# A change to a kernel

A Trainium2 kernel in raw Bass. Each change is traced through the code before it is run; then its result is given, and at the end why.

## The inputs

From the reference program:

~~~python
D_MODEL = 1024
BATCH = 1
SEQ = 512
DEPTH = 1
HEAD_DIM = 64
GROUP_WIDTH = D_MODEL // 4
MIX_WIDTH = 4 * GROUP_WIDTH
N_GROUP_HEADS = GROUP_WIDTH // HEAD_DIM
SHORT_CONV_K = 3
DSWA_CONFIGS = ((128, 1), (512, 4), (2048, 16))
POOL_WINDOWS = (2, 4, 8, 16)
POOL_GROUP = GROUP_WIDTH // len(POOL_WINDOWS)
ROPE_THETA = 500000.0
ROPE_DIM = HEAD_DIM // 4
Q_BLOCK = 128
MEM_LEN = 256
XA_HEADS = 4
XA_HEAD_DIM = D_MODEL // XA_HEADS
D_FF = ((8 * D_MODEL // 3 + 127) // 128) * 128
FFN_CONV_K = 3
RMS_EPS = 1e-6
NEG_INF = -1e30
FORGET_BIAS_INIT = 3.0
N_IN = 3 * GROUP_WIDTH + 3 * GROUP_WIDTH + 3 * GROUP_WIDTH + N_GROUP_HEADS + GROUP_WIDTH
DEPTH_2 = 2
N_A = DEPTH_2 // 2
N_B = DEPTH_2 - N_A
CHUNK = 128
D_GATE = D_MODEL
N_GROUPS = 8
GROUP_DIM = D_GATE // N_GROUPS
N_HEADS = 8
V_DIM = 2 * HEAD_DIM
QK_WIDTH = N_HEADS * 2 * HEAD_DIM
V_WIDTH = N_HEADS * V_DIM
D_FF_2 = int(math.ceil(8 * D_MODEL / 3 / 256) * 256)
EPS = 1e-6
_drawn_inputs = setup_inputs
def setup_inputs(seed=0):
    out = dict(first_inputs(seed))
    for name, value in second_inputs(seed + 1).items():
        if name != "x":
            out[name + "_2"] = value
    return out
def setup_inputs(seed=0):
    import zlib
    import numpy as np
    out = dict(_drawn_inputs(seed))
    spreads = {}
    factors = {'b_forget': 64.0,
     'pool_scale': 5.366,
     'g_xa': 8.0,
     'g_mem': 8.0,
     'g_ffn': 3.279,
     'b_norm_2': 3.349,
     'b_lambda_2': 5.808,
     'b_subln_2': 3.457}
    for name, (base, spread) in spreads.items():
        noise = np.random.default_rng([zlib.crc32(name.encode()), seed]).standard_normal(out[name].shape)
        drawn = base * np.exp(spread * noise) if base else spread * noise
        out[name] = __import__('jax').numpy.asarray(drawn.astype(out[name].dtype))
    for name, factor in factors.items():
        out[name] = (out[name] * factor).astype(out[name].dtype)
    return out
~~~

## The kernel

This version passes the check below. Parts that the changes do not touch are left out, as marked.

~~~python
import math
from contextlib import ExitStack
import numpy as np
import concourse.bass as bass
from concourse import mybir
F32 = mybir.dt.float32
F32R = mybir.dt.float32r
I32 = mybir.dt.int32
ALU = mybir.AluOpType
ACT = mybir.ActivationFunctionType
AX = mybir.AxisListType
P = 128
D = 1024
S = 512
KC = D // P
M = 256
MB = M // P
TB = S // P
HD = 64
FF = 2816
FC = FF // P
G = D // 4
GC = G // P
N_FORGET = G // HD
# ... lines 25 to 27 left out
N_SPATIAL = 8
EPS = 1e-6
MASKED = 1e30
LINE = 128 // 4
FAR = 3.0e38
ROPE_DIM = HD // 4
# ... lines 34 to 37 left out
MIX_ITEMS = 2 * GC * 2 * TB
# ... lines 39 to 44 left out
BAND = S + S - P
# ... lines 46 to 72 left out
N_CONSTS = 0
# ... lines 74 to 83 left out
def bass_two_blocks(nc, weights, x_cols, mem_cols, positions, params, consts, dil_table, head_rows, alibi_table, head_picks,
                    pool_blocks, spatial, spatial_bias, lambdas, out):
    ctx = ExitStack()
    def sem(name):
        return ctx.enter_context(nc.semaphore(name))
    def stage(name, *signals):
        return {s: sem(f"{name}_{s}") for s in signals}
    def at(const, i=None, per=0):
        return const if i is None else const + i * per
# ... lines 93 to 99 left out
    with ctx:
        def sb(name, shape, dt=F32, where=ctx):
            return where.enter_context(nc.sbuf_tensor(name, shape, dt))
        x = sb("x", [P, KC, S])
        xg_hi = sb("xg_hi", [P, KC, S], F32R)
        xg_lo = sb("xg_lo", [P, KC, S], F32R)
        w_raw = sb("w_raw", [P, 2, D])
        w_hi = sb("w_hi", [P, 2, D], F32R)
        w_lo = sb("w_lo", [P, 2, D], F32R)
# ... lines 109 to 111 left out
        lam_dot = sb("lam_dot", [P, 2])
        lam_exp = sb("lam_exp", [P, 2])
# ... lines 114 to 116 left out
        con = sb("con", [P, N_CONSTS])
# ... lines 118 to 120 left out
        square_sum = sb("square_sum", [P, S])
        lam_in = sb("lam_in", [P, 4 * HD])
        s_ctx = ExitStack()
        mix = dict(hi=sb("mix_hi", [P, KC, S], F32R, s_ctx), lo=sb("mix_lo", [P, KC, S], F32R, s_ctx))
        kv_ctx = ExitStack()
        xa = dict(hi=mix["hi"], lo=mix["lo"], k=sb("xa_k", [P, KC, M], F32, kv_ctx), v=sb("xa_v", [P, MB, D], F32, kv_ctx))
        kv_ctx.close()
        rope = dict(
            pos=sb("pos", [P, S], I32, s_ctx), ang=sb("ang", [P, S], F32, s_ctx),
            turns=sb("turns", [P, S], F32, s_ctx), red=sb("red", [P, S], F32, s_ctx),
            cos=sb("cos", [P, S], F32, s_ctx), sin=sb("sin", [P, S], F32, s_ctx),
            prod=sb("rope_prod", [P, S], F32, s_ctx), heads=sb("heads", [P, N_FORGET * P], F32, s_ctx))
        m_ctx = ExitStack()
        mix.update(
            proj=sb("proj", [P, 17, S], F32, m_ctx), v=sb("mix_v", [P, TB, 2 * G], F32, m_ctx),
# ... lines 136 to 185 left out
        xa.update(q=sb("xa_q", [P, KC, S], F32, c_ctx))
# ... lines 187 to 194 left out
            gate=sb("gate", [P, S], F32, f_ctx), h=sb("hid", [P, S], F32, f_ctx))
        f_ctx.close()
        g_ctx = ExitStack()
        sg = dict(
            hi=sb("sg_hi", [P, KC, S], F32R, g_ctx), lo=sb("sg_lo", [P, KC, S], F32R, g_ctx),
            u=sb("sg_u", [P, KC, S], F32, g_ctx), v=sb("sg_v", [P, TB, D], F32, g_ctx),
            v_hi=sb("sg_v_hi", [P, TB, D], F32R, g_ctx), v_lo=sb("sg_v_lo", [P, TB, D], F32R, g_ctx),
            v_sum=sb("sg_v_sum", [P, TB, 2], F32, g_ctx), mean=sb("sg_mean", [P, TB], F32, g_ctx),
            v_sq=sb("sg_v_sq", [P, TB], F32, g_ctx), std=sb("sg_std", [P, TB], F32, g_ctx),
# ... lines 204 to 211 left out
        da = dict(v=sb("da_v", [P, TB, D], F32, d_ctx))
# ... lines 213 to 218 left out
            alibi=sb("alibi", [P, BAND], F32, d_ctx), bias=sb("da_bias", [P, 2, BAND], F32, d_ctx),
# ... lines 220 to 222 left out
        at3["second"] = sb("at3_second", [P, 2 * DIFF_SLOTS], F32, d_ctx)
# ... lines 224 to 243 left out
        ps = ctx.enter_context(nc.psum_tensor("ps", [P, 8, S], F32))
        ident = con[:, CAT["ident"]:CAT["ident"] + P]
        ones = con[:, CAT["ones"]:CAT["ones"] + P]
# ... lines 247 to 255 stand in the diff
        x_ready = sem("x_ready")
        xg_hi_ready = sem("xg_hi_ready")
        xg_ready = sem("xg_ready")
        sq_ready = sem("squares_ready")
        summed = sem("squares_summed")
        sums_ready = sem("square_sums_ready")
        rms_ready = sem("rms_ready")
        r_ready = sem("r_ready")
        rows_sums_ready = sem("row_square_sums_ready")
# ... lines 265 to 271 stand in the diff
        a1 = stage("at1", "staged_hi", "staged", "v_staged", "scores", "least", "exps", "inv", "probs", "turned", "pt_hi", "pt",
                   "pv", "out_hi", "bias", "bias_steps")
        a2 = stage("at2", "staged_hi", "staged", "v_staged", "scores", "least", "exps", "inv", "probs", "turned", "pt_hi", "pt",
                   "pv", "out_hi", "out")
# ... lines 276 to 282 stand in the diff
                      "gu": stage("gu", "scaled", "gated", "product", "hid_hi", "hid")}
        GATED = {"gu0": 0, "gu1": FC}
        a_in = stage("a_in", "scaled", "u", "v", "steps", "v_sq", "std", "normed", "v_hi", "v_lo",
                     "w", "w_hi", "w_lo", "first", "z_done", "z", "product", "hi", "ready")
        kv = stage("kv", "v", "qk", "xb_hi", "xb", "zero")
        proj_sums = sem("residual_sums")
        early = stage("early", "first", "added")
# ... lines 290 to 298 left out
        OPENING_BANKS = (0, 1, 4, 5, 6)
        OPENING = len(OPENING_BANKS)
        ROWS = {"mix": 0, "first": 1, "a": 2, "kv": 3}
        MIX_EARLY_BANKS = (3, 2, 4, 5, 4, 5, 4, 5)
        block = ctx.enter_context(nc.Block())
# ... lines 304 to 311 stand in the diff
            def rows(u):
                sp.wait_ge(w_ready, u - 1)
                sp.dma_start(w_raw[:, u % 2, :], weights[stored(u)]).then_inc(w_loaded[u % 2], 16)
# ... lines 315 to 341 left out
            done = 2
            for name, n in UNITS:
                if name in RESIDUALS or name in EARLY:
# ... lines 345 to 349 left out
                    done = FIRST[name] + n
            rows_of(done, N_UNITS)
            for c in range(KC):
                sp.wait_ge(finals["scaled"], c + 1)
                sp.dma_start(out[:, c, :], result[:, c, :]).then_inc(finals["stored"], 16)
            sp.wait_ge(finals["stored"], 16 * KC)
        @block.tensor
        def _(pe):
            def product(to, wh, wl, xh, xl, start, stop):
                nc.tensor.matmul(to, wh, xh, start=start, stop=False)
                nc.tensor.matmul(to, wh, xl, start=False, stop=False)
# ... lines 361 to 369 stand in the diff
                    mm = product(to, wh, wl, hi[:, k, :], lo[:, k, :], k == 0, k == KC - 1)
                mm.then_inc(used, 1)
            def square_sums(norm, bank, rows_bank=None, sums=square_sum):
                pe.wait_ge(summed, KC * (NORM[norm] + 1))
                nc.tensor.matmul(ps[:, bank, :], ones, sums[:], start=True, stop=True).then_inc(sums_ready, 1)
                if rows_bank is not None:
                    for b in range(TB):
                        mm = nc.tensor.matmul(ps[:, rows_bank, b:b + 1], sums[:, b * P:(b + 1) * P],
                                              ones[:, 0:1], start=True, stop=True)
                    mm.then_inc(rows_sums_ready, 1)
# ... lines 380 to 436 left out
            def hidden(name, norm, st, base):
# ... lines 438 to 444 left out
                panel(u0 + 3, None, ps[:, base + 1, :], xg_hi, xg_lo)
                with pe.Fori(1, FC - 1) as i:
# ... lines 447 to 458 stand in the diff
            with pe.Fori(0, 4) as i:
# ... lines 460 to 897 left out
        def _(act):
            def split(u, i=None):
                if u >= N_UNITS:
                    return
                act.wait_ge(w_loaded[u % 2], at(16 * (u // 2 + 1), i, 16))
                if u >= 2:
                    act.wait_ge(used, at(u - 1, i, 2))
                nc.scalar.activation(w_hi[:, u % 2, :], w_raw[:, u % 2, :], ACT.Copy).then_inc(w_hi_ready, 1)
# ... lines 906 to 918 left out
            def norm_rms(norm, bank=None, rows_bank=None):
# ... lines 920 to 935 left out
                if rows_bank is not None:
                    if ROWS[norm]:
                        act.wait_ge(rows_ready, ROWS[norm])
                    nc.scalar.activation(rms_rows[:], ps[:, rows_bank, 0:TB], ACT.Sqrt, bias=column("eps"),
                                         scale=1.0 / D).then_inc(rows_rms_ready, 1)
            def into_residual(name, n, norm, gain, done=0):
# ... lines 942 to 952 left out
                norm_input(norm, gain, gain is None, u0 + n - LAST + 2)
            act.wait_ge(small["steps"], 1)
            nc.scalar.activation(rope["win"][:, 0:16], rope["pad"][:, 0:16], ACT.Copy)
# ... lines 956 to 969 stand in the diff
                if c >= 2:
                    act.wait_ge(summed, c - 1)
# ... lines 972 to 975 left out
                    split(u0 + 3)
# ... lines 977 to 991 stand in the diff
            nc.scalar.activation(rope["sin"][:], rope["red"][:], ACT.Sin).then_inc(rot["trig"], 1)
            nc.scalar.activation(rope["cos"][:], rope["ang"][:], ACT.Sin).then_inc(rot["trig"], 1)
# ... lines 994 to 996 left out
            for c in range(GC):
                act.wait_ge(small["conv"], c + 1)
                nc.scalar.activation(mix["hi"][:, c, :], mix["proj"][:, 1 + c, :], ACT.Copy).then_inc(small["hi"], 1)
# ... lines 1000 to 1004 left out
            act.wait_ge(gate["turned"], 1)
            nc.scalar.activation(mix["nci"][:].rearrange("p b h -> p (b h)"), ps[:, 2, 0:TB * N_FORGET], ACT.Copy,
                                 scale=-1.0).then_inc(gate["rows"], 1)
            def gate_rows(h):
                if h == 0:
                    act.wait_ge(mix_ready, 4)
                act.wait_ge(gate["turned"], h + 2)
                nc.scalar.activation(mix["proj"][:, 1 + h, :], ps[:, 6 + h % 2, :], ACT.Copy).then_inc(gate["rows"], 1)
            act.wait_ge(summed, KC)
# ... lines 1014 to 1022 stand in the diff
            act.wait_ge(used, FIRST["w_in"] + 2 * KC + 5)
            def stage_part(g, name, src, scale):
                to = at1[f"{name}{g % 2}"].rearrange("p (a n) -> p a n", a=src.shape[1])
                return nc.scalar.activation(to, src, ACT.Copy, scale=scale).then_inc(a1["staged_hi"], 1)
# ... lines 1027 to 1037 left out
            def exp(t):
                act.wait_ge(a1["least"], t + 1)
                w = P * (t % 8 // 2 + 1)
                nc.scalar.activation(at1["e"][:, t % 3, 0:w], at1["e"][:, t % 3, 0:w], ACT.Exp, scale=-1.0,
                                     bias=at1["least"][:, t % 3:t % 3 + 1],
                                     accum_out=at1["sums"][:, t % 3:t % 3 + 1]).then_inc(a1["exps"], 1)
            def hi(t):
                act.wait_ge(a1["turned"], t + 1)
# ... lines 1046 to 1048 left out
                nc.scalar.activation(turned_probs(t)[0][:, 0:w], ps[:, 2 + t % 2, 0:w], ACT.Copy).then_inc(a1["pt_hi"], 1)
            def output(g):
                act.wait_ge(a1["pv"], 8 * (g + 1))
                for h in range(2):
                    rows = slice(HD * h, HD * h + HD)
# ... lines 1054 to 1060 stand in the diff
                nc.scalar.activation(memory["sq"][:, c % 2, :], mem_input(c), ACT.Square).then_inc(mem["sq"], 1)
            def memory_out(t):
                if t == 1:
                    act.wait_ge(mem["sums"], 1)
                    nc.scalar.activation(memory["rms_rows"][:], ps[:, 5, M:M + MB], ACT.Sqrt, bias=column("eps"),
                                         scale=1.0 / D).then_inc(mem["rms"], 1)
                if t == 2:
                    act.wait_ge(mem["sums"], 2)
                    nc.scalar.activation(memory["r_cols"][:], ps[:, 5, 0:M], ACT.Copy).then_inc(mem["rms"], 1)
                m = t // 2 - 1
                if t % 2 == 0 and 0 <= m < 2 * KC:
                    if m in (KC + 3, KC + 7):
                        h = (m - KC) // 4
                        act.wait_ge(mem["r"], 1)
                        for b in range(MB):
# ... lines 1076 to 1079 left out
                            nc.scalar.activation(xa["v"][:, b, h * S:(h + 1) * S], ps[:, 6 + b, :], ACT.Copy,
                                                 scale=memory["r_rows"][:, b:b + 1]).then_inc(mem["v_ready"], 1)
# ... lines 1082 to 1171 left out
            def conv_turn(i, first):
# ... lines 1173 to 1175 left out
                for s, (src, to) in enumerate(((ffn["ua"], ffn["ta"]), (ffn["ug"], ffn["tg"]))):
# ... lines 1177 to 1181 left out
                    nc.scalar.activation(to[:], src[:, 2:S + 2], ACT.Copy,
                                         scale=column("w_ffconv", at(2 * 2 * FC + s * FC, i, 1))).then_inc(st["tapped"], 1)
# ... lines 1184 to 1188 left out
            split(FIRST["down"] + 2)
            conv_gate(None, FC - 1)
# ... lines 1191 to 1198 stand in the diff
                k = KC * NORM["a"] + c
                act.wait_ge(summed, k - 1)
                nc.scalar.activation(squares[:, c % 2, :], x[:, c, :], ACT.Square, scale=column("g_first", c)).then_inc(sq_ready, 1)
# ... lines 1202 to 1208 left out
            for h in range(2):
# ... lines 1210 to 1217 left out
                for b in range(TB):
                    bank = ((2, 3, 4, 5), (6, 7, 0, 1))[h][b]
                    nc.scalar.activation(sg["v"][:, b, h * S:(h + 1) * S], ps[:, bank, :], ACT.Gelu_apprx_tanh,
                                         scale=r_rows[:, b:b + 1], accum_out=sg["v_sum"][:, b, h:h + 1]).then_inc(a_in["v"], 1)
# ... lines 1222 to 1253 left out
            def swiglu(name, norm, base):
                st, done = ffn_stages["gu"], GATED[name]
                split(FIRST[name] + 2)
                norm_rms(norm, (base + 2) % 8)
                def turn(i, first):
                    act.wait_ge(st["scaled"], at(2 * done + 1, i, 2))
                    nc.scalar.activation(ffn["gate"][:], ffn["tg"][:], ACT.Silu).then_inc(st["gated"], 1)
# ... lines 1261 to 1263 left out
                    act.wait_ge(st["product"], at(done + 1, i, 1))
                    nc.scalar.activation(ffn["hi"][:, bass.ds(at(0, i, 1), 1), :].rearrange("p a n -> p (a n)"), ffn["h"][:],
                                         ACT.Copy).then_inc(st["hid_hi"], 1)
                turn(None, True)
                with act.Fori(1, FC) as i:
# ... lines 1269 to 1275 stand in the diff
            norm_rms("kv", 6, 7)
            for h in range(2):
                for u in range(u0 + 4 * h + 2 * (h == 0), u0 + 4 * h + 4):
                    split(u + 2)
                    if h:
                        for c in range(2 * (u - u0 - 4), 2 * (u - u0 - 4) + 2):
                            nc.scalar.activation(da["xb_hi"][:, c, :], x[:, c, :], ACT.Copy,
                                                 scale=column("b_norm", c)).then_inc(kv["xb_hi"], 1)
                act.wait_ge(used, u0 + 4 * h + 4)
                act.wait_ge(rows_ready, ROWS["kv"] + 1)
                for b in range(TB):
                    bank = ((2, 3, 4, 5), (6, 7, 0, 1))[h][b]
                    nc.scalar.activation(da["v"][:, b, h * S:(h + 1) * S], ps[:, bank, :], ACT.Copy,
                                         scale=r_rows[:, b:b + 1]).then_inc(kv["v"], 1)
# ... lines 1290 to 1292 left out
            def diff_item(n):
# ... lines 1294 to 1301 left out
                def exp(n):
                    w = P * (n % TB + 1)
                    for h in range(2):
                        k = 2 * (n % DIFF_SLOTS) + h
                        act.wait_ge(a3["least"], 2 * n + h + 1)
                        nc.scalar.activation(at3["e"][:, k, 0:w], at3["e"][:, k, 0:w], ACT.Exp, scale=-1.0,
                                             bias=at3["least"][:, k:k + 1], accum_out=at3["sums"][:, k:k + 1]).then_inc(a3["exps"], 1)
                def second(n):
# ... lines 1310 to 1312 left out
                    nc.scalar.activation(at3["e"][:, k, 0:w], at3["e"][:, k, 0:w], ACT.Copy,
                                         scale=at3["second"][:, k:k + 1]).then_inc(a3["weighed"], 1)
# ... lines 1315 to 1321 left out
                if live(n - 1):
                    exp(n - 1)
                if live(n - 2):
                    second(n - 2)
                if panel_due(n):
# ... lines 1327 to 1338 stand in the diff
                    heads_hi(0)
                if n == 27:
# ... lines 1341 to 1381 left out
        def _(dve):
            def split(u, i=None):
                if u >= N_UNITS:
                    return
                dve.wait_ge(w_hi_ready, at(u + 1, i, 2))
                nc.vector.tensor_tensor(w_lo[:, u % 2, :], w_raw[:, u % 2, :], w_hi[:, u % 2, :].bitcast(F32),
                                        ALU.subtract).then_inc(w_ready, 1)
# ... lines 1389 to 1432 left out
            def early_sum(name, j, bank):
                if j % 2:
                    dve.wait_ge(used, FIRST[name] + j // 2 + 1)
                else:
                    dve.wait_ge(early["first"], FIRSTS[name] + j // 2 + 1)
                nc.vector.tensor_tensor(x[:, j, :], ps[:, bank, :], x[:, j, :], ALU.add).then_inc(early["added"], 1)
            for c in range(KC):
# ... lines 1440 to 1449 stand in the diff
                split(u)
            dve.wait_ge(loads["early"], 16 * N_EARLY)
            for h in range(2):
                a, b = (lam_in[:, (2 * h + k) * HD:(2 * h + k + 1) * HD] for k in range(2))
                nc.vector.tensor_tensor_reduce(a, a, b, 1.0, 0.0, ALU.mult, ALU.add, lam_dot[:, h:h + 1]).then_inc(lams["dots"], 1)
            nc.vector.tensor_tensor(par[:, AT["a_gain"]:AT["a_gain"] + KC], par[:, AT["g_first"]:AT["g_first"] + KC],
                                    par[:, AT["a_norm"]:AT["a_norm"] + KC], ALU.mult).then_inc(lams["dots"], 1)
            nc.vector.tensor_scalar(subln[:], column("b_subln"), 1.0 - LAMBDA_INIT, None, ALU.mult).then_inc(lams["dots"], 1)
# ... lines 1458 to 1475 left out
            step(nc.vector.tensor_scalar(turns, ang, 1.0 / TWO_PI, ROUNDER, ALU.mult, ALU.add), rot["steps"])
            step(nc.vector.tensor_scalar(turns, turns, -ROUNDER, None, ALU.add), rot["steps"])
            step(nc.vector.scalar_tensor_tensor(out=red, in0=turns, scalar=-TURN_1, in1=ang, op0=ALU.mult, op1=ALU.add), rot["steps"])
            input_panel(OPENING)
            for part in (TURN_2, TURN_3, TURN_4):
                step(nc.vector.scalar_tensor_tensor(out=red, in0=turns, scalar=-part, in1=red, op0=ALU.mult, op1=ALU.add), rot["steps"])
            step(nc.vector.tensor_scalar(red, red, PI_BELOW, -PI_BELOW, ALU.min, ALU.max), rot["steps"])
            step(nc.vector.scalar_tensor_tensor(out=ang, in0=red, scalar=-1.0, in1=red, op0=ALU.mult, op1=ALU.max), rot["steps"])
# ... lines 1484 to 1492 stand in the diff
                if p == 0:
                    step(nc.vector.tensor_scalar(g3, g2, 2.0, None, ALU.add), gate["steps"])
                    step(nc.vector.reciprocal(g1, g3), gate["steps"])
                if p == 1:
                    step(nc.vector.tensor_tensor(g3, g2, g1, ALU.mult), gate["steps"])
                    step(nc.vector.tensor_tensor(g4, g3, g3, ALU.mult), gate["steps"])
                if p == 2:
                    step(nc.vector.tensor_scalar(g1, g4, 1.0 / 15, None, ALU.mult), gate["steps"])
# ... lines 1501 to 1504 left out
                if p == 5:
                    step(nc.vector.scalar_tensor_tensor(out=g1, in0=g1, scalar=1.0, in1=g3, op0=ALU.add, op1=ALU.mult),
                         gate["steps"])
                    step(nc.vector.tensor_scalar(g2, mix["proj"][0:N_FORGET, 0, :], column("b_forget", 0, slice(0, N_FORGET)),
                                                 0.0, ALU.add, ALU.min), gate["steps"])
                if p == 6:
                    step(nc.vector.scalar_tensor_tensor(out=g2, in0=g1, scalar=-2.0, in1=g2, op0=ALU.mult, op1=ALU.add),
                         gate["steps"])
# ... lines 1513 to 1519 stand in the diff
                split(u0 + 11 + p)
# ... lines 1521 to 1536 left out
                nc.vector.tensor_tensor(mix["lo"][:, c, :], mix["proj"][:, 1 + c, :], mix["hi"][:, c, :].bitcast(F32),
                                        ALU.subtract).then_inc(mix_ready, 1)
            for c in range(GC):
                dve.wait_ge(small["hi"], GC + c + 1)
                nc.vector.scalar_tensor_tensor(out=mix["lo"][:, GC + c, :], in0=ps[:, c, :], scalar=column("pool_scale", c),
                                               in1=mix["hi"][:, GC + c, :].bitcast(F32), op0=ALU.mult,
                                               op1=ALU.subtract).then_inc(mix_ready, 1)
# ... lines 1544 to 1579 left out
            def probs(t):
                w = P * (t % 8 // 2 + 1)
                k = t % 3
                dve.wait_ge(a1["exps"], t + 1)
                nc.vector.reciprocal(at1["inv"][:, k:k + 1], at1["sums"][:, k:k + 1]).then_inc(a1["inv"], 1)
                dve.wait_ge(a1["inv"], t + 1)
                nc.vector.tensor_scalar(at1["e"][:, k, 0:w], at1["e"][:, k, 0:w], at1["inv"][:, k:k + 1], None,
                                        ALU.mult).then_inc(a1["probs"], 1)
# ... lines 1588 to 1597 left out
                    ins = nc.vector.tensor_tensor(mix["lo"][rows, 4 + g, :], ps[0:HD, 4 + h, :], mix["hi"][rows, 4 + g, :].bitcast(F32),
                                                  ALU.subtract)
# ... lines 1600 to 1623 left out
            for j in range(2):
                early_sum("w_out_early", j, MIX_EARLY_BANKS[j])
# ... lines 1626 to 1635 stand in the diff
                if t % 8 == 1 and g < 2 * GC:
                    stage_qk(g)
# ... lines 1638 to 1674 left out
            def probs(t):
                k = t % 3
                dve.wait_ge(a2["exps"], t + 1)
                nc.vector.reciprocal(at2["inv"][:, k:k + 1], at2["sums"][:, k:k + 1]).then_inc(a2["inv"], 1)
                dve.wait_ge(a2["inv"], t + 1)
                nc.vector.tensor_scalar(at2["e"][:, k, :], at2["e"][:, k, :], at2["inv"][:, k:k + 1], None,
                                        ALU.mult).then_inc(a2["probs"], 1)
# ... lines 1682 to 1691 left out
                    nc.vector.tensor_tensor(xa["lo"][:, XC * h + d, :], ps[:, 4 + d, :], xa["hi"][:, XC * h + d, :].bitcast(F32),
                                            ALU.subtract).then_inc(a2["out"], 1)
# ... lines 1694 to 1740 left out
                nc.vector.tensor_tensor(chunk(ffn["lo"], at(done, i, 1)), ffn["h"][:],
                                        chunk(ffn["hi"], at(done, i, 1)).bitcast(F32), ALU.subtract).then_inc(st["hid"], 1)
# ... lines 1743 to 1767 left out
            split(FIRST["down"] + 2)
            conv_product(None, FC - 1)
# ... lines 1770 to 1776 stand in the diff
            ins.then_inc(a_in["w"], 1)
            u0 = FIRST["a_v"]
# ... lines 1779 to 1781 left out
            nc.vector.reciprocal(first["r"][:], square_sum[:]).then_inc(r_ready, 1)
# ... lines 1783 to 1807 left out
            nc.vector.tensor_tensor(sg["w_lo"][:], sg["w"][:], sg["w_hi"][:].bitcast(F32), ALU.subtract).then_inc(a_in["w_lo"], 1)
# ... lines 1809 to 1838 left out
                nc.vector.tensor_tensor(sg["lo"][:, g, :], sg["u"][:, g, :], sg["hi"][:, g, :].bitcast(F32),
                                        ALU.subtract).then_inc(a_in["ready"], 1)
# ... lines 1841 to 1850 left out
            for p in range(2, KC):
# ... lines 1852 to 1857 left out
                    if p == TB - 1:
                        v_lo(p)
# ... lines 1860 to 1866 stand in the diff
                    product_lo(g)
                    product_lo(g + 1)
# ... lines 1869 to 1873 left out
            def swiglu(name, norm, base):
                st, done = ffn_stages["gu"], GATED[name]
# ... lines 1876 to 1888 left out
                    nc.vector.tensor_tensor(chunk(ffn["lo"], at(0, i, 1)), ffn["h"][:], chunk(ffn["hi"], at(0, i, 1)).bitcast(F32),
                                            ALU.subtract).then_inc(st["hid"], 1)
# ... lines 1891 to 1909 left out
            def panel_out(p, bank):
# ... lines 1911 to 1916 left out
                else:
                    scaled(da["k"], bank, kv["qk"])
# ... lines 1919 to 1925 stand in the diff
                    w = P * (b + 1)
                    if n >= DIFF_SLOTS:
                        dve.wait_ge(a3["turned"], n + 1 - DIFF_SLOTS)
# ... lines 1929 to 1935 stand in the diff
                        nc.vector.tensor_tensor_reduce(at3["e"][:, k, 0:w], ps[:, h, 0:w],
                                                       da["bias"][:, s % 2, S - P - b * P:S - P - b * P + w], 1.0, FAR,
                                                       ALU.add, ALU.min, at3["least"][:, k:k + 1]).then_inc(a3["least"], 1)
                def inverse(n):
                    k = 2 * (n % DIFF_SLOTS)
                    dve.wait_ge(a3["exps"], 2 * n + 2)
                    nc.vector.reciprocal(at3["inv"][:, k:k + 2], at3["sums"][:, k:k + 2]).then_inc(a3["inv"], 1)
                    dve.wait_ge(a3["inv"], n + 1)
                    nc.vector.tensor_scalar(at3["second"][:, k + 1:k + 2], at3["inv"][:, k + 1:k + 2], lam[:, 0:1], None,
                                            ALU.mult).then_inc(a3["second"], 1)
                def probs(n):
                    w = P * (n % TB + 1)
                    k = 2 * (n % DIFF_SLOTS)
                    dve.wait_ge(a3["weighed"], n + 1)
                    nc.vector.scalar_tensor_tensor(out=at3["e"][:, k, 0:w], in0=at3["e"][:, k, 0:w],
                                                   scalar=at3["inv"][:, k:k + 1], in1=at3["e"][:, k + 1, 0:w], op0=ALU.mult,
                                                   op1=ALU.subtract).then_inc(a3["probs"], 1)
# ... lines 1953 to 2042 left out
        def _(pool):
            def sum_squares(norm, sums=square_sum):
                n = NORM[norm]
                for c in range(KC):
# ... lines 2047 to 2049 left out
                        nc.gpsimd.tensor_copy(sums[:], squares[:, 0, :]).then_inc(summed, 1)
                    else:
# ... lines 2052 to 2058 stand in the diff
            pool.dma_start(rope["heads"][:], head_rows).then_inc(loads["tables"], 16)
            pool.dma_start(mix["dil"][:], dil_table).then_inc(loads["tables"], 16)
# ... lines 2061 to 2078 left out
                nc.gpsimd.tensor_tensor(mix["proj"][:, 1 + c, :], b_, rope["win"][:, 0:S], ALU.mult).then_inc(small["steps"], 1)
# ... lines 2080 to 2084 left out
                step(nc.gpsimd.tensor_copy(u[:, 16:], mix["proj"][:, 7 + c, :]))
# ... lines 2086 to 2107 left out
            with pool.Fori(0, GC) as c:
                for m in range(8):
# ... lines 2110 to 2112 left out
                    to = mix["proj"][:, 5 + m % 2, 0:w]
                    nc.gpsimd.tensor_tensor(to, mix["proj"][:, bass.ds(1 + h + c * 2, 1), 0:w].rearrange("p a n -> p (a n)"),
                                            mix["nci"][:, b, bass.ds(h + c * 2, 1)].to_broadcast([P, w]), ALU.add).then_inc(a1["bias_steps"], 1)
                    pool.wait_ge(a1["bias_steps"], at(m + 1, c, 8))
                    to = mix["proj"][:, 5 + m % 2, w - P:w]
                    nc.gpsimd.tensor_tensor(to, to, causal, ALU.add).then_inc(a1["bias"], 1)
            sum_squares("xa")
            for norm in ("ffn", "first", "ffn0", "kv"):
# ... lines 2121 to 2127 stand in the diff
                for k, (name, src) in enumerate(parts):
                    n = src.shape[1]
                    hi, lo = (at3[f"{name}{half}{set_}"][:].rearrange("p (a n) -> p a n", a=n) for half in ("hi", "lo"))
                    nc.gpsimd.tensor_tensor(hi, src, da["zero"][:].unsqueeze(2).to_broadcast(src.shape),
                                            ALU.add).then_inc(a3["staged_hi"], 1)
# ... lines 2133 to 2145 left out
                        nc.gpsimd.tensor_tensor(da["bias"][:, s, :], da["alibi"][:], column("slopes", at(s, c, 2)).to_broadcast([P, BAND]),
                                                ALU.mult).then_inc(a3["bias"], 1)
# ... lines 2148 to 2185 left out
    con = np.zeros((P, N_CONSTS), np.float32)
# ... lines 2187 to 2284 left out
~~~

## The check

Each version is built for the chip and then run in the instruction-level simulator with its race detector on. The run must end, and the outputs must be finite and agree with the reference within bounds. A version can fail by a data race, a semaphore race, a deadlock, NaN or inf, wrong values, a read of memory that it has not written, or a refusal by the build. The simulator fills memory that was never written with NaN and refuses most reads of bytes that still belong to an earlier tile.

## Change 1, to the kernel above

~~~diff
--- before.py
+++ after.py
@@ -247,9 +247,10 @@
         causal = con[:, CAT["causal"]:CAT["causal"] + P]
         def column(name, c=0, rows=slice(0, P)):
             return par[rows, bass.ds(AT[name] + c, 1)]
-        loads = stage("loaded", "input", "second", "rest", "con", "early", "tables", "mem", "spatial", "alibi")
-        N_EARLY, N_TABLES = 2, 3
+        loads = stage("loaded", "input", "half", "next", "second", "rest", "con", "early", "tables", "later")
+        N_EARLY, N_TABLES, N_MEM, N_SPATIAL_TABLES = 2, 3, 3, 2
         w_loaded = [sem("weights_loaded_0"), sem("weights_loaded_1")]
+        first_half = sem("first_half_hi_lo")
         w_hi_ready = sem("weights_hi_ready")
         w_ready = sem("weights_ready")
         used = sem("units_used")
@@ -265,7 +266,7 @@
         rows_rms_ready = sem("row_rms_ready")
         rows_ready = sem("r_rows_ready")
         w_in = stage("w_in", "evacuated", "v_ready")
-        gate = stage("gate", "steps", "abs", "exp", "c", "turned", "rows")
+        gate = stage("gate", "steps", "abs_exp", "c", "turned", "rows")
         rot = stage("rope", "steps", "trig", "swapped", "prod", "prod_cos", "done")
         small = stage("mixer", "steps", "conv", "pooled", "product", "hi")
         mix_ready = sem("mix_ready")
@@ -276,7 +277,7 @@
         a3 = stage("at3", "staged_hi", "staged", "v_staged", "scores", "least", "exps", "inv", "second", "weighed", "probs",
                    "turned", "pt_hi", "pt", "pv", "out", "bias", "sq", "summed", "rms", "spread", "normed", "out_hi",
                    "out_lo")
-        lams = stage("lambda", "dots", "exps", "done")
+        lams = stage("lambda", "dots", "exps_done")
         mem = stage("mem", "hi", "lo", "sq", "summed", "sums", "rms", "r", "k_ready", "values", "v_ready")
         xqs = stage("xq", "ready")
         ffn_stages = {"up": stage("up", "scaled", "tapped", "steps", "gated", "product", "hid_hi", "hid", "zero"),
@@ -304,8 +305,10 @@
         @block.sync
         def _(sp):
             sp.dma_start(par[:], params).then_inc(loads["input"], 16)
-            sp.dma_start(x[:, 0:2, :], x_cols[:, 0:2, :]).then_inc(loads["input"], 16)
-            sp.dma_start(w_raw[:, 0, :], weights[0]).then_inc(w_loaded[0], 16)
+            sp.dma_start(x[:, 0, :], x_cols[:, 0, :]).then_inc(loads["input"], 16)
+            sp.dma_start(w_raw[:, 0, 0:S], weights[0, :, 0:S]).then_inc(loads["half"], 16)
+            sp.dma_start(x[:, 1, :], x_cols[:, 1, :]).then_inc(loads["next"], 16)
+            sp.dma_start(w_raw[:, 0, S:], weights[0, :, S:]).then_inc(w_loaded[0], 16)
             sp.dma_start(x[:, 2:KC // 2, :], x_cols[:, 2:KC // 2, :]).then_inc(loads["second"], 16)
             sp.dma_start(x[:, KC // 2:, :], x_cols[:, KC // 2:, :]).then_inc(loads["rest"], 16)
             sp.dma_start(w_raw[:, 1, :], weights[1]).then_inc(w_loaded[1], 16)
@@ -361,9 +364,17 @@
                 return nc.tensor.matmul(to, wl, xh, start=False, stop=stop)
             def tile(s, k):
                 return w_hi[:, s, k * P:(k + 1) * P], w_lo[:, s, k * P:(k + 1) * P]
-            def panel(u, i, to, hi, lo, chunks_ready=None):
-                pe.wait_ge(w_ready, at(u + 1, i, 2))
+            def panel(u, i, to, hi, lo, chunks_ready=None, half_way=None):
+                if u:
+                    pe.wait_ge(w_ready, at(u + 1, i, 2))
+                else:
+                    pe.wait_ge(first_half, 2)
                 for k in range(KC):
+                    if k == KC // 2:
+                        if u == 0:
+                            pe.wait_ge(w_ready, 1)
+                        if half_way is not None:
+                            half_way()
                     if chunks_ready is not None:
                         pe.wait_ge(xg_ready, chunks_ready + k + 1)
                     wh, wl = tile(u % 2, k)
@@ -447,12 +458,13 @@
                     for s in range(2):
                         pe.wait_ge(st["scaled"], at(before + s + 1, i, 2))
                         panel(u0 + 2 + s, i, ps[:, base + s, :], xg_hi, xg_lo)
+            def input_sums():
+                pe.wait_ge(loads["con"], 16)
+                square_sums("mix", 2, 3)
             u0 = FIRST["w_in"]
             for p in range(OPENING):
-                panel(u0 + p, None, ps[:, OPENING_BANKS[p], :], xg_hi, xg_lo, None if p else 0)
-                if p == 2:
-                    pe.wait_ge(loads["con"], 16)
-                    square_sums("mix", 2, 3)
+                panel(u0 + p, None, ps[:, OPENING_BANKS[p], :], xg_hi, xg_lo, None if p else 0,
+                      input_sums if p == 3 else None)
             pe.wait_ge(w_in["evacuated"], 2)
             for p in range(OPENING, OPENING + 2):
                 panel(u0 + p, None, ps[:, p % 2, :], xg_hi, xg_lo)
@@ -956,14 +968,20 @@
             act.wait_ge(loads["input"], 2 * 16)
             u0 = FIRST["w_in"]
             for c in range(KC):
+                if c == 1:
+                    act.wait_ge(loads["next"], 16)
                 if c == 2:
                     act.wait_ge(loads["second"], 16)
                 if c == KC // 2:
                     act.wait_ge(loads["rest"], 16)
                 nc.scalar.activation(xg_hi[:, c, :], x[:, c, :], ACT.Copy, scale=column("g_mix", c)).then_inc(xg_hi_ready, 1)
                 if c == 0:
-                    split(u0)
+                    act.wait_ge(loads["half"], 16)
+                    nc.scalar.activation(w_hi[:, 0, 0:S], w_raw[:, 0, 0:S], ACT.Copy).then_inc(first_half, 1)
                 if c == 1:
+                    act.wait_ge(w_loaded[0], 16)
+                    nc.scalar.activation(w_hi[:, 0, S:], w_raw[:, 0, S:], ACT.Copy).then_inc(w_hi_ready, 1)
+                if c == KC // 2:
                     act.dma_start(con[:], consts).then_inc(loads["con"], 16)
             split(u0 + 1)
             for c in range(KC):
@@ -977,15 +995,15 @@
             split(u0 + 4)
             norm_rms("mix", 2, 3)
             act.wait_ge(lams["dots"], 4)
-            nc.scalar.activation(lam_exp[:], lam_dot[:], ACT.Exp).then_inc(lams["exps"], 1)
+            nc.scalar.activation(lam_exp[:], lam_dot[:], ACT.Exp).then_inc(lams["exps_done"], 1)
             with act.Fori(0, 3) as i:
                 split(u0 + 5, i)
                 split(u0 + 6, i)
             act.wait_ge(w_in["evacuated"], 1)
             nc.scalar.activation(rope["g1"][0:N_FORGET, :], mix["proj"][0:N_FORGET, 0, :], ACT.Abs,
-                                 bias=column("b_forget", 0, slice(0, N_FORGET))).then_inc(gate["abs"], 1)
-            act.wait_ge(gate["abs"], 1)
-            nc.scalar.activation(rope["g2"][0:N_FORGET, :], rope["g1"][0:N_FORGET, :], ACT.Exp, scale=-1.0).then_inc(gate["exp"], 1)
+                                 bias=column("b_forget", 0, slice(0, N_FORGET))).then_inc(gate["abs_exp"], 1)
+            act.wait_ge(gate["abs_exp"], 1)
+            nc.scalar.activation(rope["g2"][0:N_FORGET, :], rope["g1"][0:N_FORGET, :], ACT.Exp, scale=-1.0).then_inc(gate["abs_exp"], 1)
             split(u0 + 11)
             split(u0 + 12)
             act.wait_ge(rot["steps"], 11)
@@ -1014,9 +1032,9 @@
             act.wait_ge(r_ready, 1)
             act.wait_ge(gate["c"], 1)
             act.dma_start(squares[:].rearrange("p a t -> p (a t)"), mem_cols[:, 0:4, :].rearrange("p c t -> p (c t)")
-                          ).then_inc(loads["mem"], 16)
-            act.dma_start(square_sum[:], mem_cols[:, 4:6, :].rearrange("p c t -> p (c t)")).then_inc(loads["mem"], 16)
-            act.dma_start(mix["proj"][:, 0, :], mem_cols[:, 6:8, :].rearrange("p c t -> p (c t)")).then_inc(loads["mem"], 16)
+                          ).then_inc(loads["later"], 16)
+            act.dma_start(square_sum[:], mem_cols[:, 4:6, :].rearrange("p c t -> p (c t)")).then_inc(loads["later"], 16)
+            act.dma_start(mix["proj"][:, 0, :], mem_cols[:, 6:8, :].rearrange("p c t -> p (c t)")).then_inc(loads["later"], 16)
             act.wait_ge(rot["done"], 4)
             act.wait_ge(w_in["evacuated"], 17)
             act.wait_ge(w_in["v_ready"], TB)
@@ -1054,7 +1072,7 @@
                     nc.scalar.activation(mix["hi"][rows, 4 + g, :], ps[0:HD, 4 + h, :], ACT.Copy).then_inc(a1["out_hi"], 1)
             def memory_in(c):
                 if c == 0:
-                    act.wait_ge(loads["mem"], 3 * 16)
+                    act.wait_ge(loads["later"], N_MEM * 16)
                 nc.scalar.activation(mem_split(xg_hi, c), mem_input(c), ACT.Copy, scale=column("g_mem", c)).then_inc(mem["hi"], 1)
                 if c >= 2:
                     act.wait_ge(mem["summed"], c - 1)
@@ -1191,8 +1209,8 @@
             conv_hidden(None, FC - 1)
             split(FIRST["down"] + 3)
             act.wait_ge(st["hid"], FC)
-            act.dma_start(sg["w"][:], spatial).then_inc(loads["spatial"], 16)
-            act.dma_start(sg["b"][:].rearrange("p g t -> p (g t)"), spatial_bias).then_inc(loads["spatial"], 16)
+            act.dma_start(sg["w"][:], spatial).then_inc(loads["later"], 16)
+            act.dma_start(sg["b"][:].rearrange("p g t -> p (g t)"), spatial_bias).then_inc(loads["later"], 16)
             into_residual("down", FC, "first", "a_gain", 2)
             u0 = FIRST["a_v"]
             for c in range(KC):
@@ -1269,7 +1287,7 @@
                     turn(i, False)
             swiglu("gu0", "ffn0", 0)
             into_residual("down0", FC, "kv", "kv_norm")
-            act.dma_start(da["alibi"][:], alibi_table).then_inc(loads["alibi"], 16)
+            act.dma_start(da["alibi"][:], alibi_table).then_inc(loads["later"], 16)
             u0 = FIRST["kv_v"]
             split(u0 + 2)
             split(u0 + 3)
@@ -1327,12 +1345,12 @@
                     split(qk0 + EARLY_PANELS - 1 + n // 2 + 2)
                 if n == 8:
                     act.wait_ge(r_ready, NORM["kv"] + 1)
-                    act.dma_start(square_sum[0:4, :], head_picks[0:4, 0:4 * P]).then_inc(loads["alibi"], 16)
+                    act.dma_start(square_sum[0:4, :], head_picks[0:4, 0:4 * P]).then_inc(loads["later"], 16)
                 if n >= 11 and n % TB == 3:
                     head_square(n // TB - 2)
                 if n == 24:
                     act.wait_ge(kv["qk"], 2 * N_DIFF - 1)
-                    act.wait_ge(loads["alibi"], 2 * 16)
+                    act.wait_ge(loads["later"], (N_MEM + N_SPATIAL_TABLES + 2) * 16)
                     nc.scalar.activation(head_picks_r, square_sum[0:4, :], ACT.Copy).then_inc(a3["rms"], 1)
                     heads_rms(0)
                 if n == 25:
@@ -1440,10 +1458,16 @@
                 if c == 0:
                     dve.wait_ge(loads["input"], 2 * 16)
                 if c == 1:
-                    split(0)
+                    dve.wait_ge(first_half, 1)
+                    nc.vector.tensor_tensor(w_lo[:, 0, 0:S], w_raw[:, 0, 0:S], w_hi[:, 0, 0:S].bitcast(F32),
+                                            ALU.subtract).then_inc(first_half, 1)
+                    dve.wait_ge(loads["next"], 16)
                 if c == 2:
                     dve.wait_ge(loads["second"], 16)
                 if c == KC // 2:
+                    dve.wait_ge(w_hi_ready, 1)
+                    nc.vector.tensor_tensor(w_lo[:, 0, S:], w_raw[:, 0, S:], w_hi[:, 0, S:].bitcast(F32),
+                                            ALU.subtract).then_inc(w_ready, 1)
                     dve.wait_ge(loads["rest"], 16)
                 gained("mix", "g_mix", c)
             for u in range(1, 4):
@@ -1484,9 +1508,9 @@
             step(nc.vector.tensor_scalar(ang, ang, -1.0, math.pi / 2, ALU.mult, ALU.add), rot["steps"])
             for p in range(OPENING + 1, 9):
                 input_panel(p)
-            dve.wait_ge(lams["exps"], 1)
+            dve.wait_ge(lams["exps_done"], 1)
             nc.vector.tensor_scalar(lam[:], lam_exp[:, 0:1], lam_exp[:, 1:2], LAMBDA_INIT, ALU.subtract,
-                                    ALU.add).then_inc(lams["done"], 1)
+                                    ALU.add).then_inc(lams["exps_done"], 1)
             counted[0] = 0
             g1, g2, g3, g4 = (t[0:N_FORGET, :] for t in (rope["g1"], rope["g2"], rope["g3"], rope["g4"]))
             def gate_steps(p):
@@ -1513,7 +1537,7 @@
                     step(nc.vector.memset(g3, 1.0), gate["steps"])
                 if p == 7:
                     nc.vector.tensor_tensor_scan(mix["c_rows"][0:N_FORGET, :], g3, g2, 0.0, ALU.mult, ALU.add).then_inc(gate["c"], 1)
-            dve.wait_ge(gate["exp"], 1)
+            dve.wait_ge(gate["abs_exp"], 2)
             for p in range(8):
                 dve.wait_ge(used, u0 + 10 + p)
                 scaled(mix["proj"][:, 9 + p, :], 1 - p % 2, w_in["evacuated"])
@@ -1626,10 +1650,10 @@
             for t in range(MIX_ITEMS + 6):
                 if 0 <= t - 4 < MIX_ITEMS:
                     lo(t - 4)
+                if 0 <= t - 2 < MIX_ITEMS:
+                    probs(t - 2)
                 if t < MIX_ITEMS:
                     least(t)
-                if 0 <= t - 2 < MIX_ITEMS:
-                    probs(t - 2)
                 if t % 8 == 5 and t > 8:
                     output(t // 8 - 1)
                 g = t // 8 + 1
@@ -1770,7 +1794,7 @@
             conv_lo(None, FC - 1)
             split(FIRST["down"] + 3)
             into_residual("down", FC, "first", "a_gain", 2, 2)
-            dve.wait_ge(loads["spatial"], 2 * 16)
+            dve.wait_ge(loads["later"], (N_MEM + N_SPATIAL_TABLES) * 16)
             for g in range(N_SPATIAL):
                 wg = sg["w"][:, g * P:(g + 1) * P]
                 ins = nc.vector.tensor_tensor(wg, wg, con[:, CAT["keep"]:CAT["keep"] + P], ALU.mult)
@@ -1860,7 +1884,7 @@
                 else:
                     g = 2 * (p - SPATIAL_FROM)
                     if p == SPATIAL_FROM:
-                        dve.wait_ge(loads["spatial"], 2 * 16)
+                        dve.wait_ge(loads["later"], (N_MEM + N_SPATIAL_TABLES) * 16)
                     gated(g)
                     split(u0 + p + 2)
                     gated(g + 1)
@@ -1919,7 +1943,7 @@
             for p in range(EARLY_PANELS):
                 panel_out(p, 2 + p)
                 split(qk0 + p + 2)
-            dve.wait_ge(lams["done"], 1)
+            dve.wait_ge(lams["exps_done"], 2)
             def diff_item(n):
                 def least(n):
                     s, b = n // TB, n % TB
@@ -1929,7 +1953,7 @@
                     if b == 0:
                         dve.wait_ge(a3["bias"], s + 1)
                     if n == 0:
-                        dve.wait_ge(loads["alibi"], 16)
+                        dve.wait_ge(loads["later"], (N_MEM + N_SPATIAL_TABLES + 1) * 16)
                     for h in range(2):
                         k = 2 * (n % DIFF_SLOTS) + h
                         dve.wait_ge(a3["scores"], 2 * n + h + 1)
@@ -2052,7 +2076,7 @@
                         pool.wait_ge(summed, k)
                         nc.gpsimd.tensor_tensor(sums[:], sums[:], squares[:, c % 2, :], ALU.add).then_inc(summed, 1)
             nc.gpsimd.memset(rope["pad"][:, 0:16], 0.0).then_inc(small["steps"], 1)
-            pool.wait_ge(loads["input"], 2 * 16)
+            pool.wait_ge(loads["rest"], 16)
             pool.dma_start(rope["pos"][:], positions).then_inc(loads["early"], 16)
             pool.dma_start(lam_in[:], lambdas).then_inc(loads["early"], 16)
             pool.dma_start(rope["pool_w"][:], pool_blocks).then_inc(loads["tables"], 16)
@@ -2121,7 +2145,7 @@
                 sum_squares(norm)
                 if norm == "first":
                     sum_squares("a", first["sums"])
-            pool.wait_ge(loads["alibi"], 16)
+            pool.wait_ge(loads["later"], (N_MEM + N_SPATIAL_TABLES + 1) * 16)
             pool.wait_ge(kv["zero"], 1)
             pool.wait_ge(kv["v"], 8)
             def parts_of(set_, n_split, c, *parts):
~~~

### Trace

1. Hunks in order.
 - Semaphores: `half`, `next`, `later` and `first_half` are new. `mem`, `spatial` and `alibi` fold into `later`, `abs`/`exp` into `abs_exp`, and lambda `exps`/`done` into `exps_done`.
 - SP: the opening loads of x chunks 0 and 1 and of `w_raw` slot 0 are split.
 - PE: `panel` waits on `first_half`, then on `w_ready`. The input square sums (banks 2, 3) move into the middle of panel 3.
 - ACT: half splits, and the consts DMA moves to c == 4. Renamed lambda and gate signals follow, then the memory, spatial, alibi and head-pick loads on `later`.
 - DVE: half splits, renamed waits, and `probs(t - 2)` before `least(t)`.
 - Pool: the first wait changes from `input` 32 to `rest` 16, and the alibi wait becomes `later` 96.

2. Opening loads. `input` reaches 32 from par and x chunk 0, and both ACT and DVE wait for 32 before c = 0. Chunk 1 is guarded by `next` 16 on ACT at c == 1 and on DVE at c == 1, before `gained`. Chunks 2–3 and 4–7 keep `second` and `rest`. Each DMA has a full 16 on its own semaphore, or all 32 are awaited, so no partial count passes. Every x chunk is covered.

3. `w_raw` slot 0. Columns 0:512 are guarded by `half` 16 and columns 512:1024 by `w_loaded[0]` 16, both on ACT. ACT writes `w_hi[:, 0, 0:S]` and brings `first_half` to 1. DVE waits for 1, writes `w_lo` 0:S and brings it to 2. The second increment cannot precede the first. The second half goes through `w_hi_ready` 1 and then `w_ready` 1. DVE reads raw bytes only after ACT's signals, which follow the load waits. All four halves are written before PE reads them.

4. Can SP overwrite slot 0 too soon? The unit 2 load waits `w_ready >= 1`, incremented by DVE's second-half subtract. The first-half subtract is earlier on the same queue, and the Trainium skill gives VectorE a strict FIFO, with a drain between ops. ACT's reads precede both subtracts through `first_half` and `w_hi_ready`. The next increment of `w_loaded[0]` comes from that unit 2 load, after ACT's wait for 16. No overwrite and no ambiguous count.

5. PE panel 0. k = 0..3 uses tile columns 0..511, after `first_half` 2. At k = 4, columns 512..639, it waits `w_ready` 1. For k = 7 the earlier wait holds. Units 1 and up keep `w_ready >= u + 1`. The branch uses the Python unit number, so loop bodies with a nonzero base keep their register-based wait. `xg_ready` still gates each chunk of panel 0. Coverage matches the halves exactly.

6. Does the opening deadlock? DVE at c == 4 waits `w_hi_ready` 1. ACT supplies it at c == 1, needing only `w_loaded[0]`. ACT needs nothing from DVE there. DVE then gives `w_ready` 1 and the remaining `xg_ready` counts. No cycle.

7. Square sums inside panel 3. Banks are 0, 1, 4, 5, 6 for the panels, so panel 3 is open in bank 5 while the sums go to banks 2 and 3. A `start` clears written bits only in its own bank, per the Trainium skill's page on PSUM, so bank 5's partial sum survives. Panel 3 needs `w_ready` 4. ACT's `split(u0 + 3)` and `split(u0 + 4)` precede `norm_rms("mix", 2, 3)`, and they need `used` 2 and 3, from panels finished before panel 3. DVE's splits 1–3 directly follow its chunk loop. The consts DMA is issued after `rest`, and PE waits `con` 16 before reading `ones`. Neither side waits on a later one.

8. Removed Pool wait on `input`. Might Pool read par or x without an edge? Its immediate work is DMA issue, which reads neither. The square sums take `squares`, produced by ACT after ACT's `input` wait of 32, so later par reads inherit an edge through `sq_ready`. The exact Pool lines after the DMAs are left out. The printed reads (`slopes`, `causal`) are much later. No exposed access is printed.

9. `abs_exp`: Abs gives 1, ACT waits 1, Exp gives 2, DVE waits 2. `exps_done`: ACT gives 1, DVE waits 1 and gives 2, DVE waits 2 before using `lam`. Each increment follows the wait on the one before. Ordered chains.

10. `later`. Mem: three DMAs, 48, awaited by ACT in `memory_in(0)`. ACT issues the spatial pair after that wait, reaching 80. DVE waits 80. Does the alibi increment come while 80 is being awaited? ACT issues alibi after `into_residual("down0", ...)`, which depends on DVE work behind both waits for 80. Alibi reaches 96, awaited by Pool before staging and by DVE at n == 0.

11. Could head picks satisfy a wait for 96? ACT issues that DMA at n == 8. By then ACT has run exps for earlier items, which wait on `least`, hence on DVE's wait for 96 and on scores built from Pool-staged operands, behind Pool's wait. The final wait is (3 + 2 + 2) * 16 = 112, all seven DMAs. Each batch starts after the previous batch's waiters, which answers the skill's warning on shared DMA semaphores. Within a batch only the full total is awaited.

12. DVE order swap. At t = 2, `probs(0)` waits `exps` 1, which needs `least(0)`. At t = 20, `probs(18)` waits `exps` 19, needing `least(18)`, issued two trips before. At t = MIX_ITEMS + 1 = 33, `probs(31)` runs and `least` is absent. Slots: t = 20 has `least` in 2 and `probs(18)` in 0, so they are disjoint. Could exp(t−2) need `least(t)`? Its printed wait is only `least` t−1. Preceding ACT work, such as `hi`, waits on turns of earlier items. The PE ordering is left out. The printed lines show no cycle.

13. Semaphores: loads stays at nine names, `first_half` adds one, and gate and lambda drop one each, net one fewer. No new memory. The new half-slices are plain SBUF operands on ACT and DVE, with the same dtypes as the full split.

14. Forecast: the riskiest access is the reuse of `w_raw` slot 0 after split halves, closed by `w_ready` coming from the later DVE subtract. The shared `later` semaphore is closed by the waits between batches. No fault was found. The remaining doubt is in the left-out PE and Pool lines.

Verdict before the run: it passes the check (chance of passing: 86 in 100).

### Result

The version passed the check. It also gave the right result on a Trainium2 chip.

## Why change 1 passed

A near version failed with a data race:

~~~text
RaceCondition: Single-core race (core 0)
READ(w_hi) without proper synchronization with prior op WRITE(w_hi) which is Activation instruction #201, but this READ is only synchronized with Activation instructions through #196.
Prior Instruction I-6583 : ACT Activation wait:S[units_used]>=44 out=[dt.float32r@w_hi_set+1024:[[2048, 128], [1, 1024]]] in=[dt.float32@w_raw_set+1024:[[2048, 128], [1, 1024]], 0, 1, 0] func=ActivationFunctionType.Copy  update:S[weights_hi_ready]++1
[cut]
~~~

From that version to this one:

~~~diff
--- before.py
+++ after.py
@@ -366,5 +366,5 @@
                 return w_hi[:, s, k * P:(k + 1) * P], w_lo[:, s, k * P:(k + 1) * P]
             def panel(u, i, to, hi, lo, chunks_ready=None, half_way=None):
-                if chunks_ready is None:
+                if u:
                     pe.wait_ge(w_ready, at(u + 1, i, 2))
                 else:
@@ -372,6 +372,6 @@
                 for k in range(KC):
                     if k == KC // 2:
-                        if chunks_ready is not None:
-                            pe.wait_ge(w_ready, u + 1)
+                        if u == 0:
+                            pe.wait_ge(w_ready, 1)
                         if half_way is not None:
                             half_way()
~~~

The place most easily broken is the test in `panel` that picks which weight wait PE takes. Unit 0 is split in halves, so PE may start its first four chunks on `first_half` 2 and take `w_ready` 1 at `k == KC // 2`. Any other unit needs its whole split before k = 0. `if u:` with `pe.wait_ge(w_ready, at(u + 1, i, 2))` gives exactly that.

The near version branched on `chunks_ready is None`. A later panel that passes `chunks_ready` then took `first_half` 2, met long before, and reached `w_ready` only at half way, so its first chunks read `w_hi` unguarded. The message fits. The write waits for `units_used` >= 44, and ACT's `split(u)` waits for `used` at u - 1, so it is unit 45, in slot 1. Its output is `w_hi_set+1024` with 1024 columns, a full split rather than a half. The calling panel is not printed and the printed part of the message does not name the reader. Only PE waits differ between the two versions, so the reader is a PE matmul of panel 45. The deciding rule comes from the code and the message: the reader must wait for the split of the unit it reads.

The shared `later` counts hold because each batch is issued only after the earlier batch's waiters.

The trace in hindsight. The forecast was right. Step 5 decided it: units 1 and up keep `w_ready >= u + 1`, and only unit 0 takes the half-way wait. One step is too narrow: step 6 says that ACT needs only `w_loaded[0]` at c == 1, but its queue also waits for `input`, `half` and `next` before that. All of these are SP loads, and the wait before them, on `small["steps"]`, is met by Pool's opening memset, which waits for nothing, so the conclusion of no cycle stands. Step 14 named the reuse of `w_raw` slot 0 as the riskiest access, while the near version broke on the wait before PE's reads of `w_hi`. Step 5 did not ask what happens to later panels that pass `chunks_ready`, which is what the near version got wrong. Steps 8 and 12 rested partly on left-out Pool, ACT and PE lines. The pass settles those doubts for the simulator, and the correct chip run agrees without proving every order.

To carry over. When a first tile is loaded and split in halves under its own semaphore, check that the branch choosing the weaker early wait selects that unit alone, and not every call that shares some other argument with it.
